# A change to a kernel

A Trainium2 kernel in raw Bass. Each change is traced through the code before it is run; then its result is given, and at the end why.

## The inputs

From the reference program:

~~~python
D_MODEL = 2048
BATCH = 1
SEQ = 256
DEPTH = 1
N_MEM = 256
N_MIXERS = 2
EXPAND = 2
INNER = EXPAND * D_MODEL
XA_HEADS = 4
XA_WIDTH = INNER // 4
XA_DIM = XA_WIDTH // XA_HEADS
MIX_WIDTH = INNER - XA_WIDTH
DN_HEAD_DIM = 128
DN_V_HEADS = MIX_WIDTH // DN_HEAD_DIM
DN_QK_HEADS = DN_V_HEADS // 2
DN_QK_WIDTH = DN_QK_HEADS * DN_HEAD_DIM
DN_CONV = 4
DN_CHUNK = 64
DN_MIX_COLS = 2 * DN_QK_WIDTH + MIX_WIDTH + 2 * DN_V_HEADS
DN_PROJ = DN_MIX_COLS + XA_WIDTH + INNER
SB_HEAD_DIM = 128
SB_HEADS = MIX_WIDTH // SB_HEAD_DIM
SB_BLOCK = 128
SB_MIX_COLS = 3 * MIX_WIDTH
SB_PROJ = SB_MIX_COLS + XA_WIDTH + INNER
EPS = 1e-6
D_MIX = D_MODEL
D_POOL = D_MIX // 2
POOL_WINDOWS = (2, 4, 8, 16)
N_POOL_GROUPS = len(POOL_WINDOWS)
POOL_GROUP = D_POOL // N_POOL_GROUPS
D_ATTN = D_MIX - D_POOL
N_HEADS = 8
HEAD_DIM = D_ATTN // N_HEADS
IDX_HEADS = 16
IDX_DIM = 64
INDEXER_SCALE = (IDX_HEADS * IDX_DIM) ** -0.5
MAX_TOPK = 256
Q_BLOCK = 128
N_BUCKETS = 32
MAX_DISTANCE = 128
def setup_inputs(seed=0):
    out = dict(first_inputs(seed))
    for name, value in second_inputs(seed + 1).items():
        if name != "x":
            out[name + "_2"] = value
    return out
def setup_inputs(seed=0):
    import zlib
    import numpy as np
    out = dict(_drawn_inputs(seed))
    spreads = {}
    factors = {'mem_norm_g': 8.0,
     'xa_q_norm_g': 8.0,
     'xa_k_norm_g': 8.0,
     'dn_out_norm_g': 3.756,
     'ln2_b_2': 2.79}
    for name, (base, spread) in spreads.items():
        noise = np.random.default_rng([zlib.crc32(name.encode()), seed]).standard_normal(out[name].shape)
        drawn = base * np.exp(spread * noise) if base else spread * noise
        out[name] = __import__('jax').numpy.asarray(drawn.astype(out[name].dtype))
    for name, factor in factors.items():
        out[name] = (out[name] * factor).astype(out[name].dtype)
    return out
~~~

## The kernel

This version passes the check below. Parts that the changes do not touch are left out, as marked.

~~~python
import math
from contextlib import ExitStack
import numpy as np
import concourse.bass as bass
from concourse import mybir
F = mybir.dt.float32
R = mybir.dt.float32r
U32 = mybir.dt.uint32
ALU = mybir.AluOpType
ACT = mybir.ActivationFunctionType
AX = mybir.AxisListType
KB = 256
NRAW = 3
ALPHA = 2.0 ** 0.25
# ... lines 15 to 22 stand in the diff
FILL = 1.3
POOL = (6, 7, 4, 5, 2, 3, 0, 1)
# ... lines 25 to 27 left out
for _n, _w in (("ident", 128), ("tri", 128), ("blk", 128), ("mt", 128), ("ms", 128), ("nm1", 128),
               ("nmt1", 128), ("mt2", 128), ("mt4", 128), ("mt8", 128), ("mt16", 128), ("mt32", 128),
               ("flip", 128), ("ones", 128), ("iota", 128), ("causal", 128), ("chunk", 2), ("iota16", 16),
# ... lines 31 to 33 left out
NCON = _off
# ... lines 35 to 75 left out
    hot = (np.arange(32)[:, None] == bucket[None, :]).astype(np.float32)
    return c, inv, hot
# ... lines 78 to 83 stand in the diff
    for g in range(10):
        fill += [("v", nv), ("v", nv + 1)]
# ... lines 86 to 91 left out
FILLS = fill_order()
# ... lines 93 to 105 left out
    def wait_ge(self, sem, n):
        if self.passed.get(sem.name, 0) < n:
            self.passed[sem.name] = n
            self.e.wait_ge(sem, n)
    def step(self, ins):
        self.n += 1
        ins.then_inc(self.mine, 1)
        return self.n
    def own(self, n=None):
        self.wait_ge(self.mine, n or self.n)
# ... lines 116 to 123 left out
class Plan:
    def __init__(self, steps):
        self.steps = steps
    def do(self, name, *at):
        if name in self.steps:
            self.steps[name](*at)
# ... lines 130 to 146 left out
        for kt in range(16):
# ... lines 148 to 207 left out
        for n, (kind, i) in enumerate(FILLS):
# ... lines 209 to 257 left out
    def gates(self, st):
# ... lines 259 to 263 left out
        st = {"v": 0, "n": False, "g": 0, "z": set(), "y": set(), "p": set()}
# ... lines 265 to 387 left out
    def pace(self, st, stage):
        if st["sel"]:
            st["pace"] += SPARSE_RATE[stage]
            if st["pace"] >= 1:
                st["pace"] -= 1
                next(st["sparse"], None)
# ... lines 394 to 403 stand in the diff
            for _ in self.unit(PEER + 128 * half + j, per=6):
                seln += SEL_RATE
                if half == 0 and not st["sel"] and seln >= 1:
                    seln -= 1
# ... lines 408 to 425 stand in the diff
        for j in range(64):
# ... lines 427 to 432 stand in the diff
                self.do("prep", 2 * n + h)
# ... lines 434 to 439 stand in the diff
    def run(self):
        do = self.do
# ... lines 442 to 476 left out
        st = {"r": 0}
# ... lines 478 to 488 left out
        st = {"s": 0, "sel": False, "pace": 0.0, "sparse": self.sparse()}
# ... lines 490 to 502 left out
        for half in range(2):
# ... lines 504 to 539 left out
    def at(self, name, n):
        return self[name], n + (SEM_OF[name][1] if name in SEM_OF else 0)
def build(nc, D, out, scratch):
    ctx = ExitStack()
    with ctx:
        def sb(name, shape, dt):
            return ctx.enter_context(nc.sbuf_tensor(name, shape, dt))
        S = Sems(nc, ctx)
        at = S.at
        con = sb("cons", [128, NCON], F)
        vec = sb("vecs", [128, NVEC], F)
        keep = sb("keep", [128, 352], F)
        raw = sb("raw", [128, NRAW, 2048], F)
        WH = sb("WH", [128, 4, 1024], R)
        WL = sb("WL", [128, 4, 1024], R)
        PS = ctx.enter_context(nc.psum_tensor("PS", [128, 8, 512], F))
# ... lines 556 to 570 left out
        def f(kb, n):
            return view(kb, n, F)
        def r(kb, n):
            return view(kb, n, R)
        def C(name):
            o, w = CON[name]
            return con[:, o:o + w]
        def vc(name, i=0, n=1):
            o, _ = VEC[name]
            return vec[:, o + i:o + i + n]
        def bc(ap, n, axis=1):
            w = ap.shape[1]
            return ap.unsqueeze(1).broadcast_to([128, n, w]) if axis == 1 else ap.unsqueeze(2).broadcast_to([128, w, n])
        def k3(ap):
            return ap.rearrange("p (k t) -> p k t", t=256)
        def tile(ap, i, n=1):
            return ap[:, i * 256:(i + n) * 256]
        def quarter(ap, c):
            return ap[:, c * 1024:c * 1024 + 1024]
        def tok(p):
            return slice(p * 128, p * 128 + 128)
        def blk(ap, i):
            return ap[:, i * 128:i * 128 + 128]
# ... lines 594 to 597 left out
        def done(n):
            return 2 * n + 2
# ... lines 600 to 608 left out
        for half in range(2):
# ... lines 610 to 615 left out
        N_GAIN = {True: "mem_g", False: "norm_g"}
# ... lines 617 to 677 left out
        X1, X1H, X1L = f(32, 4096), r(48, 4096), r(64, 4096)
# ... lines 679 to 688 left out
        hank = bass.AP(scratch["bias"].tensor, scratch["bias"].offset, [[1, 128], [384, 8], [1, 256]])
# ... lines 690 to 699 left out
        H2H, H2L = H2[:, 0:4096], H2[:, 4096:8192]
# ... lines 701 to 707 stand in the diff
        idx = IDX.rearrange("p (q k) -> p q k", k=16)
# ... lines 709 to 712 left out
        I1T, I2T, GTT = f(57, 256), f(58, 256), f(59, 256)
        CC = f(76, 64 * ND)
# ... lines 715 to 736 stand in the diff
        def ct_last(c):
            return CT[:, 448 * c + ND + 128:448 * c + 448]
        def sync_program(e):
            s = Lane(e)
            for c in range(4):
# ... lines 742 to 748 stand in the diff
                e.dma_start(out[0, tok(p), 1024:2048], OUT[p][:, 1024:2048]).then_inc(S["st_sync"], 16)
# ... lines 750 to 752 left out
            s.wait_ge(*at("st_h", 16))
            for n in range(NUNIT - NRAW, NUNIT):
                s.wait_ge(*at(f"raw{n % NRAW}", 16 * (n // NRAW + 1)))
        def tensor_program(e):
            p = Lane(e)
            def mm(o, l, x, start, stop):
                return e.matmul(o, l, x, start=start, stop=stop)
            def tr(o, i):
                return e.transpose(o, i, C("ident"))
# ... lines 762 to 765 left out
            def n_sum(first, kt):
                p.wait_ge(*at("n_square", kt // 4 + (1 if first else 5)))
# ... lines 768 to 770 left out
            def feed(n):
# ... lines 772 to 801 left out
                if n < WO:
# ... lines 803 to 805 left out
                    else:
                        kind, k = FILLS[i - 2]
# ... lines 808 to 861 left out
                if n < PEER:
# ... lines 863 to 865 left out
                    else:
# ... lines 867 to 879 stand in the diff
                elif n == WO:
                    p.wait_ge(*at("y_lo", AT_CHUNK[x] + 1))
                elif n == WO + 1:
                    p.wait_ge(*at("y_lo", AT_CHUNK[16 + x] + 1))
                elif n == WO2:
# ... lines 885 to 888 left out
                elif n == WQ:
                    p.wait_ge(*at("h2_lo", x // 2 + 1))
            now = {}
            def unit_mm(n, h, part, per):
                if h == 0 and part == 0:
                    now[0] = feed(n)
                XH, XL, bank, start, stop = now[0]
                k = (n % 2) * 2 + h
                for kt in range(part * per // 3, (part + 1) * per // 3):
                    x = 8 * h + kt
# ... lines 899 to 910 stand in the diff
                    t = mm(PS[:, bank, 0:256], wl, XH[:, x, :], False, stop and x == 15)
                if kt == 7:
                    t.then_inc(S["used"], 1)
# ... lines 914 to 1117 left out
            def bias():
# ... lines 1119 to 1197 left out
            def stat_(m):
                p.wait_ge(*at("dev", m + 1))
                mm(PS[:, 2, 0:256], C("ones"), tile(X1, m), m == 0, m == 15)
                p.wait_ge(*at("dev_sq", m + 1))
                mm(PS[:, 3, 0:256], C("ones"), f(84 + m % 4, 256), m == 0, m == 15).then_inc(S["stat"], 1)
            def h_turn(it):
                t, c = divmod(it, 4)
                b = 4 + it % 4
                p.wait_ge(*at("h2_lo", 8))
                p.wait_ge(*at("pm_lo", {4: 5, 5: 6, 6: 3, 7: 4}[b]))
# ... lines 1208 to 1214 stand in the diff
                p.wait_ge(*at("qe", i + 1))
                p.wait_ge(*at("ld_sub", 16))
# ... lines 1217 to 1219 left out
                for t in range(2):
                    m = mm(PS[:, b, t * 128:t * 128 + 128], f(76 + i % 4, 256)[:, tok(t)], SUB[:, i % 2, :], True, True)
                m.then_inc(S["qs"], 1)
            def s_turn(n, which):
                p.wait_ge(*at("s_add", 2 * n + which + 1))
# ... lines 1225 to 1227 left out
                tr(PS[:, 2, which * 128:which * 128 + 128], SEL).then_inc(S["s_turn"], 1)
            def s_gate(n):
# ... lines 1230 to 1251 stand in the diff
            def u_out(half, j, tq):
                for name, some in (("gelu_gated", tq > 0), ("gelu", tq < ND)):
                    if some:
                        count[name] += 1
                        gelus[64 * half + j] = (name, count[name])
# ... lines 1257 to 1272 stand in the diff
                    wh, wl = WH[:, k, d * 512:d * 512 + 512], WL[:, k, d * 512:d * 512 + 512]
                    o = PS[:, 4 + 2 * h + d, :]
                    mm(o, ct_last(c), wh, start, False)
                    m = mm(o, ct_last(c), wl, False, stop)
                if half and j == 63:
                    m.then_inc(S["v_last"], 1)
                for d in range(2):
                    wh, wl = WH[:, k, d * 512:d * 512 + 512], WL[:, k, d * 512:d * 512 + 512]
# ... lines 1281 to 1284 left out
                m.then_inc(S["used"], 1)
            def end():
                for d in range(4):
                    p.wait_ge(*at("y2_last", d + 1))
                    mm(PS[0:64, 4 + d, :], C("fold"), ACC[:, 2048 + d * 512:2560 + d * 512], True, True).then_inc(S["folded"], 1)
# ... lines 1290 to 1297 left out
        def vector_program(e):
# ... lines 1299 to 1303 left out
                return ts(o, a, s, None, op)
# ... lines 1305 to 1316 stand in the diff
                lo_part(1)
# ... lines 1318 to 1325 left out
            def n_split(first, kt):
                v.wait_ge(*at("n_hi", kt + (1 if first else 17)))
                stt(tile(N_LO[first], kt), tile(TMP, kt), vc(N_GAIN[first], kt), tile(N_HI[first], kt).bitcast(F), ALU.mult,
                    ALU.subtract).then_inc(S["n_lo"], 1)
# ... lines 1330 to 1514 left out
            def bias():
# ... lines 1516 to 1587 left out
            def pm(g, d):
                i = 2 * g + d
                v.wait_ge(*at("pm_hi", 2 * (3 - g) + d + 1))
                stt(tile(XL2, i), PS[:, 2 + i % 6, 0:256], vc("pools", i), tile(XH2, i).bitcast(F), ALU.mult,
                    ALU.subtract).then_inc(S["pm_lo"], 1)
            def r1_out(m):
                v.wait_ge(*at("used", done(WO2 + m)))
                stt(tile(X1, m), tile(X1, m), ALPHA, PS[:, m % 2, 0:256], ALU.mult, ALU.add).then_inc(S["r1"], 1)
# ... lines 1596 to 1600 left out
            def dev(m):
                v.own()
                v.wait_ge(*at("r1", m + 1))
                tt(tile(X1, m), tile(X1, m), CM, ALU.subtract).then_inc(S["dev"], 1)
# ... lines 1605 to 1615 left out
            def h2(c):
                if c < 8:
                    x = k3(X1)[:, 2 * c:2 * c + 2, :]
                    a = v.step(tt(x, x, bc(RS, 2), ALU.mult))
                    v.own(a)
                    tt(x, x, bc(MR, 2), ALU.subtract).then_inc(S["h2_norm"], 1)
# ... lines 1622 to 1628 stand in the diff
                e.max_index(out=i16[:, 0:8], in_max=v16[:, 0:8], in_values=vals)
# ... lines 1630 to 1634 left out
            def key_top(hs, t):
# ... lines 1636 to 1638 left out
                v.wait_ge(*at("used", done(WQ - 1)))
# ... lines 1640 to 1682 left out
            def s_add(n, which):
# ... lines 1684 to 1688 left out
                e.tensor_reduce(SEL, hot, AX.X, ALU.add).then_inc(S["s_add"], 1)
# ... lines 1690 to 1707 left out
            def s_exp(n):
# ... lines 1709 to 1722 left out
            def s_gout(n):
# ... lines 1724 to 1726 left out
                copy(GTT[:, dense(n)], g).then_inc(S["s_out"], 1)
# ... lines 1728 to 1748 left out
            def sp_sum():
# ... lines 1750 to 1752 left out
                v.step(tt(x, x, GB[0][LAST, :], ALU.add))
                v.own()
# ... lines 1755 to 1784 stand in the diff
            def u_out(half, j, tq):
                if tq < ND:
                    count["gelu"] += 1
                if tq:
                    count["gated"] += 1
                    late.append((count["gated"], half, j, tq))
                    while len(late) > 1:
# ... lines 1792 to 1806 stand in the diff
                v.wait_ge(*at("ld_hn", 16))
                v.wait_ge(*at("acc_v", 4))
                v.wait_ge(*at("acc_a", 4))
                v.step(stt(x, quarter(HN, c)[rows, :], ALPHA, x, ALU.mult, ALU.add))
            def v_evac():
                v.wait_ge(*at("used", done(PEER + 127)))
                for i in range(0, 8, 2):
                    copy(ACC[:, i * 512:i * 512 + 512], PS[:, i, :]).then_inc(S["acc_v"], 1)
            def end():
                v.own()
                v.wait_ge(*at("gated", count["gated"]))
                for d in range(4):
                    x = ACC[:, 2048 + d * 512:2560 + d * 512]
                    v.wait_ge(*at("v_last", d // 2 + 1))
                    tt(x, x, PS[:, 4 + d, :], ALU.add).then_inc(S["y2_last"], 1)
                v.wait_ge(*at("used", done(NUNIT - 1)))
                for t in range(2):
                    for d in range(4):
                        x = OUT[t][:, d * 512:d * 512 + 512]
                        if t == 0:
                            tt(x, x, PS[:, d, :], ALU.add).then_inc(S["y2"], 1)
# ... lines 1828 to 1838 left out
                for t in range(2):
                    for c in range(2):
# ... lines 1841 to 1845 left out
                        stt(x, x, stat(16 + t), LB[:, o], ALU.mult, ALU.add).then_inc(S["out_t"], 1)
            Plan({"prep": prep, "begin": begin, "n_root": n_root, "n_scale": n_scale, "n_split": n_split, "hn_sum": hn_sum,
# ... lines 1848 to 1851 left out
                  "bias": bias, "ki_out": ki_out, "index": index, "topk": topk, "v2_turn": v2_turn, "aw": aw, "an": an,
# ... lines 1853 to 1859 stand in the diff
            a = Lane(e, S["act_own"])
            def act(o, i, fn, scale=1.0, bias=0.0, acc=None):
                if acc is None:
                    return e.activation(o, i, fn, scale=scale, bias=bias)
                return e.activation(o, i, fn, scale=scale, bias=bias, accum_out=acc)
            def loads():
                e.dma_start(con[:, :], D["con"]).then_inc(S["ld_con"], 16)
# ... lines 1867 to 1869 left out
            def hi_part(q):
                n, h = divmod(q, 2)
                k = (n % 2) * 2 + h
                a.wait_ge(*at(f"raw{n % NRAW}", 16 * (n // NRAW + 1)))
                if n >= 2:
                    a.wait_ge(*at("used", q - 3))
# ... lines 1876 to 1882 stand in the diff
                if not first:
# ... lines 1884 to 1889 left out
            def n_root(first):
                a.wait_ge(*at("n_sum", 1 if first else 2))
                act(N_RT[first], PS[:, N_BANK[first], 0:256], ACT.Sqrt, scale=1.0 / 2048,
                    bias=C("eps6")).then_inc(S["n_root"], 1)
            def n_split(first, kt):
                a.wait_ge(*at("n_scaled", kt // 4 + (1 if first else 5)))
                act(tile(N_HI[first], kt), tile(TMP, kt), ACT.Identity,
                    scale=vc(N_GAIN[first], kt)).then_inc(S["n_hi"], 1)
            def mk_out(i):
                a.wait_ge(*at("used", done(KV + i)))
                e.copy(tile(MK, i), PS[:, i % 2, 0:256]).then_inc(S["mk"], 1)
            def hn_sum(which):
                a.wait_ge(*at("hn_sum", HN_N[which]))
                act(HN_ST[which], PS[:, 2, 0:8], ACT.Sqrt, scale=1.0 / 256, bias=C("eps6")).then_inc(S["hn_root"], 1)
            def mv_out(i):
                a.wait_ge(*at("used", done(KV + 8 + i)))
# ... lines 1906 to 1908 left out
            def ab_out(_):
                a.wait_ge(*at("used", done(AB_)))
# ... lines 1911 to 2050 left out
            def aw(it):
                P, st = AW_P[it % 2][:, 0:128 * (it % 2 + 1)], AW_ST[it % 2]
                a.wait_ge(*at("aw_max", it + 1))
                act(P, P, ACT.Exp, bias=st[:, 0:1], acc=st[:, 2:3]).then_inc(S["aw_exp"], 1)
# ... lines 2055 to 2057 left out
            def pu_out(i):
                a.wait_ge(*at("used", done(PU + i)))
                a.wait_ge(*at("ld_hk", 16))
                e.copy(tile(PT_, POOL[i]), PS[:, i % 2, 0:256]).then_inc(S["pu"], 1)
            def pm(g, d):
# ... lines 2063 to 2065 left out
                act(tile(XH2, i), PS[:, 2 + i % 6, 0:256], ACT.Identity, scale=vc("pools", i)).then_inc(S["pm_hi"], 1)
            def dev(m):
# ... lines 2068 to 2071 left out
                act(f(84 + m % 4, 256), tile(X1, m), ACT.Square).then_inc(S["dev_sq"], 1)
            def ln1():
                a.wait_ge(*at("stat", 16))
                act(MU, PS[:, 2, 0:256], ACT.Copy, scale=1.0 / 2048).then_inc(S["ln1_mu"], 1)
                a.wait_ge(*at("ln1_var", 1))
                act(RS, RS, ACT.Sqrt, bias=C("eps5")).then_inc(S["ln1_sd"], 1)
            def h2(c):
                if c == 8:
# ... lines 2080 to 2088 stand in the diff
                a.wait_ge(*at("used", done(WQ - 1)))
                e.copy(STG[:, t, c * 512:c * 512 + 512], PS[:, 4 + it % 4, :]).then_inc(S["h_out"], 1)
            def qs_out(i):
                a.wait_ge(*at("used", done(WQ + i)))
                a.wait_ge(*at("h2_lo", 8))
                if i >= 4:
# ... lines 2095 to 2100 stand in the diff
                a.wait_ge(*at("s_shift", t + 1))
                act(SEL, SEL, ACT.Exp).then_inc(S["s_exp"], 1)
            def sp_gate():
# ... lines 2104 to 2113 stand in the diff
                    if k == 3:
                        a.step(x)
                a.own()
                for k in range(4):
# ... lines 2118 to 2147 stand in the diff
                for i in range(1, 8, 2):
                    e.copy(ACC[:, i * 512:i * 512 + 512], PS[:, i, :]).then_inc(S["acc_a"], 1)
            def end():
                for t in range(2):
                    for d in range(4):
                        o = slice(d * 512, d * 512 + 512)
# ... lines 2154 to 2159 left out
                act(stat(14, 2), stat(12, 2), ACT.Sqrt, scale=1.0 / 2048, bias=C("eps5")).then_inc(S["y2_sd"], 1)
                for t in range(2):
                    a.wait_ge(*at("out_t", 2 * t + 1))
                    e.dma_start(out[0, tok(t), 0:1024], OUT[t][:, 0:1024]).then_inc(S["st_act"], 16)
            Plan({"loads": loads, "prep": prep, "n_square": n_square, "begin": begin, "n_root": n_root, "n_split": n_split,
                  "mk_out": mk_out, "hn_sum": hn_sum, "mv_out": mv_out, "ab_out": ab_out, "sg_exp": sg_exp,
                  "sg_post": sg_post, "xq_out": xq_out, "ca_score": ca_score, "ca_value": ca_value, "qk_out": qk_out,
                  "v_out": v_out, "z_out": z_out, "rn_root": rn_root, "dn_decay": dn_decay, "dn_low": dn_low,
# ... lines 2168 to 2174 stand in the diff
            tt = e.tensor_tensor
            def begin():
# ... lines 2177 to 2234 left out
            def bias():
# ... lines 2236 to 2271 left out
            def sub_load():
                g_.wait_ge(*at("used", done(WQ - 1)))
                g_.wait_ge(*at("pm_lo", 8))
                e.dma_start(SUB, D["sub"]).then_inc(S["ld_sub"], 16)
            def h_store():
                g_.wait_ge(*at("h_out", 8))
                e.dma_start(scratch["h"], STG).then_inc(S["st_h"], 16)
            def s_add(n, which):
                if n == 0 and which:
                    g_.wait_ge(*at("sp_index", 2))
                    e.dma_start(EI[0:64, :], EXPERT[64:128, 0:64].bitcast(U32)).then_inc(S["ld_index"], 16)
# ... lines 2283 to 2286 left out
            def sp_load():
                g_.wait_ge(*at("st_h", 16))
                g_.wait_ge(*at("s_out", 6))
                for half in range(2):
                    e.dma_start(XS[64 * half:64 * half + 64, :], scratch["h"][64:128, 1, :]).then_inc(S["ld_xs"], 16)
# ... lines 2292 to 2299 left out
                                     in_offset=bass.IndirectOffsetOnAxis(ap=EI[:, r:r + 1], axis=0)).then_inc(
                                         S[f"ld_row{b}"], 16)
# ... lines 2302 to 2307 stand in the diff
                g_.wait_ge(*at("used", done(PEER + 191)))
                g_.wait_ge(*at("st_h", 16))
                e.dma_start(HN, scratch["h"].rearrange("p a d -> p (a d)")).then_inc(S["ld_hn"], 16)
                e.dma_start(LG, D["ln2g"]).then_inc(S["ld_ln2"], 16)
                e.dma_start(LB, D["ln2b"]).then_inc(S["ld_ln2"], 16)
# ... lines 2313 to 2319 stand in the diff
        block.tensor(tensor_program)
# ... lines 2321 to 2323 left out
def layout(inputs):
# ... lines 2325 to 2341 left out
    con, inv, hot = constants()
# ... lines 2343 to 2362 left out
def kernel(**inputs):
# ... lines 2364 to 2367 left out
    D = {k: nc.dram_tensor(f"in_{k}", v.shape, mybir.dt.from_np(v.dtype), kind="ExternalInput").ap()
# ... lines 2369 to 2375 stand in the diff
~~~

## The check

Each version is built for the chip and then run in the instruction-level simulator with its race detector on. The run must end, and the outputs must be finite and agree with the reference within bounds. A version can fail by a data race, a semaphore race, a deadlock, NaN or inf, wrong values, a read of memory that it has not written, or a refusal by the build. The simulator fills memory that was never written with NaN and refuses most reads of bytes that still belong to an earlier tile.

## Change 1, to the kernel above

~~~diff
--- before.py
+++ after.py
@@ -15,8 +15,8 @@
 BIG = 1e30
 ND, NS = 192, 64
 NQ = ND // 4
-SPARSE_RATE = (0.02, 0.3, 0.08, 0.36)
-SEL_RATE = 0.22
+SPARSE_RATE = (0.13, 0.26, 0.03, 0.36)
+SEL_RATE = 0.28
 NZ0 = 0
 LEAD = 8
 WAITS = (1, 2, 2, 1, 1)
@@ -78,6 +78,10 @@
 KV, AB_, XQ_, QK_, VZ, WO, KIWI, QI_, KQ, V2, PU, WO2, WQ, PEER = (
     0, 16, 17, 25, 49, 105, 137, 138, 146, 162, 170, 178, 194, 210)
 NUNIT = 466
+def plain(n):
+    return PEER <= n < PEER + 64
+def split(q):
+    return q + 1 - min(max(q + 1 - 2 * PEER, 0), 128)
 def fill_order():
     fill = [("v", i) for i in range(4)]
     nv, nz = 4, 0
@@ -394,10 +398,9 @@
     def peer(self, half, st):
         hots = mms = applied = 0
         seln = 0.0
-        self.do("u_begin", half)
         for j in range(64):
-            due = NQ if j >= 60 else int(NQ * (j + 2) / 62) if half else int(NQ * max(0, j - 25) / 35)
-            due = min(due, hots + 2, NQ) if st["sel"] else 0
+            due = NQ if j >= 60 else int(NQ * max(0, j - 22) / 38)
+            due = min(due, hots + 2, NQ) if st["sel"] and half == 0 else 0
             side = [("g_apply", q) for q in range(applied, mms)]
             side += [("g_mm", q) for q in range(mms, hots)] + [("g_hots", q) for q in range(hots, due)]
             applied, mms, hots = mms, hots, max(due, hots)
@@ -408,18 +411,21 @@
                     next(st["select"], None)
                 if side:
                     name, q = side.pop(0)
-                    self.do(name, half, q, j)
+                    self.do(name, q, max(j - 1, 0))
                 self.pace(st, 2 * half)
             for name, q in side:
-                self.do(name, half, q, j)
-            self.do("u_out", half, j, 4 * applied)
-        while applied < NQ:
+                self.do(name, q, max(j - 1, 0))
+            self.do("u_sum", half, j)
+            if j:
+                self.do("u_out", half, j - 1, ND if half else 4 * applied)
+        self.do("u_out", half, 63, ND if half else 4 * applied)
+        while half == 0 and applied < NQ:
             for q in range(applied, mms):
-                self.do("g_apply", half, q, 64)
+                self.do("g_apply", q, 64)
             for q in range(mms, hots):
-                self.do("g_mm", half, q, 64)
+                self.do("g_mm", q, 64)
             for q in range(hots, min(hots + 2, NQ)):
-                self.do("g_hots", half, q, 64)
+                self.do("g_hots", q, 64)
             applied, mms, hots = mms, hots, min(hots + 2, NQ)
         self.do("c_begin", half)
         self.do("c_split", half, 0)
@@ -427,6 +433,8 @@
             n = PEER + 128 * half + 64 + j
             if half and j >= 8 and j % 8 == 0 and j < 40:
                 self.do("residual", j // 8 - 1)
+            if half == 0 and j in (17, 33, 49):
+                self.do("gate_load", j // 16 - 1)
             for h in range(2):
                 if h and j < 63:
                     self.do("c_split", half, j + 1)
@@ -434,6 +442,7 @@
                 self.do("vm", half, j, n, h)
                 self.pace(st, 2 * half + 1)
         if half == 0:
+            self.do("gate_load", 3)
             self.do("v_evac")
         else:
             drain(st["sparse"])
@@ -701,7 +710,8 @@
         H2_X = H2.rearrange("p (s k t) -> p s k t", s=2, t=256)
         STG = f(104, 4096).rearrange("p (a d) -> p a d", a=2)
         SUB = f(92, 256).rearrange("p (s k) -> p s k", s=2)
-        ST = f(60, 4096).rearrange("p (a s h k) -> p a s h k", a=2, s=2, h=8)
+        HF = f(60, 4096)
+        ST = f(124, 4096).rearrange("p (a s h k) -> p a s h k", a=2, s=2, h=8)
         CAND, WRK = f(32, 2048), f(40, 2048)
         VAL, IDX, IDF = f(48, 512), f(50, 512).bitcast(U32), f(52, 512)
         val = VAL.rearrange("p (q k) -> p q k", k=16)
@@ -715,22 +725,32 @@
         C3 = CC.rearrange("p (j t) -> p j t", t=ND)
         ACC = f(60, 4096)
         O1 = f(32, 2048).rearrange("p (b k i) -> p b k i", b=4, k=4)
-        O2 = f(40, 1024).rearrange("p (b k i) -> p b k i", b=4, k=4)
+        O2 = f(40, 2048).rearrange("p (b k i) -> p b k i", b=4, k=4)
         CT = r(44, 2 * 448)
-        GT = f(47.5, 2 * ND)
+        C5 = CC.rearrange("p (b q j t) -> p b j q t", b=4, j=16, t=4)
+        UZ, GT, UX = (con[:, o:o + 2 * ND] for o in (320, 832, 1216))
+        SPILL = con[:, 1216:1728], con[:, 320:832]
         XS = f(49, 2048)
         GB = [f(124, 2048), f(132, 2048)]
         NGT = con[:, 128:128 + ND]
-        EXPERT = con[:, 1280:1408]
-        GATE = con[:, 1408:1472]
+        EXPERT = C("causal")
         EI, EG, DOT = keep[:, 0:64].bitcast(U32), keep[:, 64:128], keep[:, 128:192]
         STAT = keep[:, 192:224]
         HN, LG, LB = f(0, 4096), f(16, 2048), f(24, 2048)
         def stat(i, n=1):
             return STAT[:, i:i + n]
         OUT = [ACC[:, 0:2048], XS]
+        U_BANK = (0, 1, 7)
+        def uz_of(j):
+            return UZ[:, (j % 2) * ND:(j % 2) * ND + ND]
+        def ux_of(j):
+            return UX[:, (j % 2) * ND:(j % 2) * ND + ND]
         def gt_of(j):
             return GT[:, (j % 2) * ND:(j % 2) * ND + ND]
+        def c_row(half, j, tokens=slice(0, ND)):
+            return C5[:, j // 16, j % 16, :, :] if half else C3[:, j, tokens]
+        def like(half, ap):
+            return ap.rearrange("p (q t) -> p q t", t=4) if half else ap
         def ct_of(c):
             o = 448 * c
             return CT[:, o:o + ND], CT[:, o + ND:o + 2 * ND], CT[:, o + 2 * ND:o + 448]
@@ -742,7 +762,10 @@
                 e.dma_start(quarter(MT, c), quarter(D["memT"], c)).then_inc(S[f"ld_mem{c}"], 16)
             for n in range(NUNIT):
                 if n >= NRAW:
-                    s.wait_ge(*at("lo", done(n - NRAW)))
+                    if plain(n - NRAW):
+                        s.wait_ge(*at("used", done(n - NRAW)))
+                    else:
+                        s.wait_ge(*at("lo", split(done(n - NRAW) - 1)))
                 e.dma_start(raw[:, n % NRAW, :], units[n]).then_inc(S[f"raw{n % NRAW}"], 16)
             for p in range(2):
                 s.wait_ge(*at("out_t", 2 * p + 2))
@@ -867,13 +890,17 @@
                         p.wait_ge(*at("qe", i - 1))
                     return *h2, i % 2, True, True
                 half, j = divmod(n - PEER, 128)
-                if half == 0 and j < 2:
-                    p.wait_ge(*at("qe", 15 + j))
-                elif j < 2:
-                    p.wait_ge(*at("acc_v" if j == 0 else "acc_a", 1))
+                if half == 0 and j < 3:
+                    p.wait_ge(*at("qe", 15 + min(j, 1)))
+                    if j == 2:
+                        p.wait_ge(*at("h_out", 8))
+                elif half == 0:
+                    p.wait_ge(*gelu_of(j - 3))
+                elif j < 3:
+                    p.wait_ge(*at("acc_a" if j else "acc_v", (1, 1, 4)[j]))
                 else:
-                    p.wait_ge(*gelu_of(64 * half + j - 2))
-                return None, None, j % 2, True, True
+                    p.wait_ge(*at("u_sum", j - 2))
+                return None, None, U_BANK[j % 3], True, True
             def arrived(n, x):
                 if n == 0:
                     p.wait_ge(*at("n_lo", x + 1))
@@ -899,12 +926,20 @@
                     wh = WH[:, k, kt * 128:kt * 128 + 128]
                     wl = WL[:, k, kt * 128:kt * 128 + 128]
                     arrived(n, x)
-                    p.wait_ge(*at("lo", 2 * n + h + 1))
+                    if plain(n):
+                        p.wait_ge(*at(f"raw{n % NRAW}", 16 * (n // NRAW + 1)))
+                        t = mm(PS[:, bank, 0:ND], raw[:, n % NRAW, x * 128:x * 128 + 128], HF[:, x * 256:x * 256 + ND],
+                               x == 0, x == 15)
+                        continue
+                    p.wait_ge(*at("lo", split(2 * n + h)))
                     if n >= PEER:
-                        o, xh, xl = PS[:, bank, 0:ND], H2_X[:, 0, x, 0:ND], H2_X[:, 1, x, 0:ND]
-                        mm(o, wh, xh, x == 0, False)
-                        mm(o, wh, xl, False, False)
-                        t = mm(o, wl, xh, False, x == 15)
+                        both = H2_X[:, :, x, 0:ND]
+                        if x % 2 == 0:
+                            mm(PS[:, bank, 0:2 * ND], wh, both, x == 0, False)
+                            mm(PS[:, bank, 0:ND], wl, both[:, 0, :], False, False)
+                        else:
+                            mm(PS[:, bank, 0:ND], wl, both[:, 0, :], False, False)
+                            t = mm(PS[:, bank, 0:2 * ND], wh, both, False, x == 15)
                         continue
                     mm(PS[:, bank, 0:256], wh, XH[:, x, :], start and x == 0, False)
                     mm(PS[:, bank, 0:256], wh, XL[:, x, :], False, False)
@@ -1208,7 +1243,7 @@
                 if it >= 4:
                     p.wait_ge(*at("h_out", it - 3))
                 for k in range(4):
-                    m = tr(blk(PS[:, b, :], k), tile(X1, 4 * c + k)[:, tok(t)])
+                    m = tr(blk(PS[:, b, :], k), tile(HF, 4 * c + k)[:, tok(t)])
                 m.then_inc(S["h_turn"], 1)
             def qs_out(i):
                 b = 2 + i % 2
@@ -1230,22 +1265,19 @@
                 p.wait_ge(*at("s_gate", n + 1))
                 p.wait_ge(*at("s_out", 3 * n + 2))
                 tr(PS[:, 2, 256:384], SEL).then_inc(S["s_turn"], 1)
-            def g_mm(half, q, j):
+            def g_mm(q, j):
                 ob, b = q % 4, 3 + q % 4
-                p.wait_ge(*at("g_hots", NQ * half + q + 1))
-                p.wait_ge(*at("g_rows", NQ * half + q + 1))
-                if q >= 4 or half:
-                    p.wait_ge(*at("g_apply", NQ * half + q - 3))
-                if q < 4:
-                    if half:
-                        p.wait_ge(*at("acc_v", 4))
-                        p.wait_ge(*at("acc_a", 4))
-                    elif b == 3:
-                        p.wait_ge(*at("st", 16))
-                    else:
-                        p.wait_ge(*at("h_out", b + 1))
+                p.wait_ge(*at("g_hots", q + 1))
+                if q % 2 == 0:
+                    p.wait_ge(*at("g_rows", q // 2 + 1))
+                if q >= 4:
+                    p.wait_ge(*at("g_apply", q - 3))
+                elif b == 3:
+                    p.wait_ge(*at("st", 16))
+                else:
+                    p.wait_ge(*at("h_out", b + 1))
                 for k in range(4):
-                    m = mm(PS[:, b, k * 64:k * 64 + 64], O1[:, ob, k, :], O2[:, ob, k, :], True, True)
+                    m = mm(blk(PS[:, b, :], k), O1[:, ob, k, :], O2[:, ob, k, :], True, True)
                 m.then_inc(S["g_mm"], 1)
             gelus = {}
             count = {"gelu_gated": 0, "gelu": 0}
@@ -1257,16 +1289,20 @@
             def gelu_of(u):
                 return at(*gelus[u])
             def c_begin(half):
-                p.wait_ge(*at("g_apply", NQ * half + NQ))
-                p.wait_ge(*gelu_of(64 * half + 62))
-                p.wait_ge(*gelu_of(64 * half + 63))
+                if half:
+                    p.wait_ge(*at("u_sum", 64))
+                    p.wait_ge(*at("acc_v", 4))
+                    return
+                p.wait_ge(*at("g_apply", NQ))
+                for j in (61, 62, 63):
+                    p.wait_ge(*gelu_of(j))
                 p.wait_ge(*at("s_out", 6))
                 p.wait_ge(*at("h_out", 8))
             def vm(half, j, n, h):
                 c = j % 2
                 k = (n % 2) * 2 + h
                 p.wait_ge(*at("c_lo", 64 * half + j + 1))
-                p.wait_ge(*at("lo", 2 * n + h + 1))
+                p.wait_ge(*at("lo", split(2 * n + h)))
                 ch, cl, _ = ct_of(c)
                 start, stop = j == 0, j == 63
                 for d in range(2):
@@ -1305,12 +1341,12 @@
             def lo_part(q):
                 n, h = divmod(q, 2)
                 k = (n % 2) * 2 + h
-                v.wait_ge(*at("hi", q + 1))
+                v.wait_ge(*at("hi", split(q)))
                 tt(WL[:, k, :], raw[:, n % NRAW, h * 1024:h * 1024 + 1024], WH[:, k, :].bitcast(F),
                    ALU.subtract).then_inc(S["lo"], 1)
             def prep(q):
                 for k in ((2, 3) if q == 0 else (q + 3,)):
-                    if k < 2 * NUNIT:
+                    if k < 2 * NUNIT and not plain(k // 2):
                         lo_part(k)
             def begin():
                 lo_part(0)
@@ -1622,7 +1658,7 @@
                 if c:
                     o = slice(512 * c - 512, 512 * c)
                     v.wait_ge(*at("h2_hi", c))
-                    tt(H2L[:, o], X1[:, o], H2H[:, o].bitcast(F), ALU.subtract).then_inc(S["h2_lo"], 1)
+                    tt(H2L[:, o], HF[:, o], H2H[:, o].bitcast(F), ALU.subtract).then_inc(S["h2_lo"], 1)
             def top16(vals, v16, i16, wk):
                 a = v.step(e.max(out=v16[:, 0:8], in_=vals))
                 v.own(a)
@@ -1755,30 +1791,32 @@
                 v.wait_ge(*at("ld_hn", 16))
                 v.step(stt(x, HN[LAST, 2048:4096], ALPHA, x, ALU.mult, ALU.add))
             count = {"gelu": 0, "gated": 0, "apply": 0}
-            def g_hots(half, q, j):
-                ob = q % 4
+            def g_hots(q, j):
+                ob, t = q % 4, slice(4 * q, 4 * q + 4)
                 v.wait_ge(*at("s_out", 6))
-                if q >= 4 or half:
-                    v.wait_ge(*at("g_mm", NQ * half + q - 3))
-                tt(O2[:, ob, :, :], bc(C("iota")[:, 64 * half:64 * half + 64], 4), bc(I2T[:, 4 * q:4 * q + 4], 64, 2),
-                   ALU.is_equal).then_inc(S["g_hots"], 1)
-            def c_free(half, w):
-                if half:
-                    w.wait_ge(*at("c_lo", 64))
-                    w.wait_ge(*at("c_hi", 64))
+                if q >= 4:
+                    v.wait_ge(*at("g_mm", q - 3))
+                if q % 2:
+                    v.step(tt(O2[:, ob, :, :], bc(C("iota"), 4), bc(I2T[:, t], 128, 2), ALU.is_equal))
+                    tt(O1[:, ob, :, :], bc(C("iota"), 4), bc(I1T[:, t], 128, 2), ALU.is_equal)
+                    v.own()
+                    x = tt(O2[:, ob, :, :], O2[:, ob, :, :], bc(GTT[:, t], 128, 2), ALU.mult)
                 else:
-                    w.wait_ge(*at("st_h", 16))
-                    w.wait_ge(*at("qs", 16))
-            def g_apply(half, q, jdone):
-                g = PS[:, 3 + q % 4, 0:256].rearrange("p (t j) -> p j t", t=4)
+                    x = tt(O2[:, ob, :, :], bc(C("iota"), 4), bc(I2T[:, t], 128, 2), ALU.is_equal)
+                x.then_inc(S["g_hots"], 1)
+            def c_free(w):
+                w.wait_ge(*at("st_h", 16))
+                w.wait_ge(*at("qs", 16))
+            def g_apply(q, jdone):
+                g = PS[:, 3 + q % 4, :].rearrange("p (t j) -> p j t", t=4)
                 c = slice(4 * q, 4 * q + 4)
-                v.wait_ge(*at("g_mm", NQ * half + q + 1))
+                v.wait_ge(*at("g_spill", q + 1))
                 if jdone:
                     if count["gelu"]:
                         v.wait_ge(*at("gelu", count["gelu"]))
                     x = tt(C3[:, 0:jdone, c], C3[:, 0:jdone, c], g[:, 0:jdone, :], ALU.mult)
                 if jdone < 64:
-                    c_free(half, v)
+                    c_free(v)
                     x = copy(C3[:, jdone:64, c], g[:, jdone:64, :])
                 x.then_inc(S["g_apply"], 1)
                 count["apply"] += 1
@@ -1792,15 +1830,26 @@
                         gated(*late.pop(0))
             late = []
             def gated(k, half, j, tq):
+                c = c_row(half, j, slice(0, tq))
                 v.wait_ge(*at("gelu_gated", k))
-                v.wait_ge(*at("g_apply", count["apply"]))
-                tt(C3[:, j, 0:tq], C3[:, j, 0:tq], gt_of(k - 1)[:, 0:tq], ALU.mult).then_inc(S["gated"], 1)
+                if half:
+                    v.wait_ge(*at(f"ld_gates{j // 16}", 16))
+                else:
+                    v.wait_ge(*at("g_apply", count["apply"]))
+                tt(c, c, like(half, gt_of(k - 1)[:, 0:tq]), ALU.mult).then_inc(S["gated"], 1)
+            def u_sum(half, j):
+                if half == 0:
+                    return
+                v.wait_ge(*at("u_copy", j + 1))
+                if j >= 2:
+                    v.wait_ge(*at("gelu_gated", count["gated"]))
+                tt(uz_of(j), PS[:, U_BANK[j % 3], 0:ND], ux_of(j), ALU.add).then_inc(S["u_sum"], 1)
             def c_begin(half):
                 gated(*late.pop(0))
             def c_split(half, j):
                 hi, lo, _ = ct_of(j % 2)
                 v.wait_ge(*at("c_hi", 64 * half + j + 1))
-                tt(lo, C3[:, j, :], hi.bitcast(F), ALU.subtract).then_inc(S["c_lo"], 1)
+                tt(like(half, lo), c_row(half, j), like(half, hi.bitcast(F)), ALU.subtract).then_inc(S["c_lo"], 1)
             def residual(c):
                 rows = slice(0, 128) if c < 2 else slice(0, ND - 128)
                 x = quarter(ACC, c)[rows, :]
@@ -1853,7 +1902,7 @@
                   "at": at_, "av": av, "pm": pm, "r1_out": r1_out, "mean": mean, "dev": dev, "ln1": ln1, "h2": h2,
                   "key_top": key_top, "s_begin": s_begin, "s_cand": s_cand, "s_best": s_best, "s_place": s_place,
                   "s_hot": s_hot, "s_pick": s_pick, "s_add": s_add, "s_out": s_out, "s_exp": s_exp, "s_gate": s_gate,
-                  "s_gout": s_gout, "g_hots": g_hots, "g_apply": g_apply, "u_out": u_out, "c_begin": c_begin, "c_split": c_split,
+                  "s_gout": s_gout, "g_hots": g_hots, "g_apply": g_apply, "u_sum": u_sum, "u_out": u_out, "c_begin": c_begin, "c_split": c_split,
                   "sp_use": sp_use, "sp_gate": sp_gate, "sp_sum": sp_sum,
                   "residual": residual, "v_evac": v_evac, "end": end}).run()
         def scalar_program(e):
@@ -1876,7 +1925,7 @@
                 e.copy(WH[:, k, :], raw[:, n % NRAW, h * 1024:h * 1024 + 1024]).then_inc(S["hi"], 1)
             def prep(q):
                 for k in ((2, 3) if q == 0 else (q + 3,)):
-                    if k < 2 * NUNIT:
+                    if k < 2 * NUNIT and not plain(k // 2):
                         hi_part(k)
             def n_square(first, c):
                 a.wait_ge(*at(f"ld_{N_LOAD[first]}{c}", 16))
@@ -2080,9 +2129,9 @@
                     return
                 a.wait_ge(*at("h2_norm", c + 1))
                 for kt in (2 * c, 2 * c + 1):
-                    a.step(act(tile(X1, kt), tile(X1, kt), ACT.Identity, scale=vc("ln1g", kt), bias=vc("ln1b", kt)))
+                    a.step(act(tile(HF, kt), tile(X1, kt), ACT.Identity, scale=vc("ln1g", kt), bias=vc("ln1b", kt)))
                 a.own()
-                e.copy(tile(H2H, 2 * c, 2), tile(X1, 2 * c, 2)).then_inc(S["h2_hi"], 1)
+                e.copy(tile(H2H, 2 * c, 2), tile(HF, 2 * c, 2)).then_inc(S["h2_hi"], 1)
             def h_out(it):
                 t, c = divmod(it, 4)
                 a.wait_ge(*at("h_turn", it + 1))
@@ -2095,6 +2144,7 @@
                     a.wait_ge(*at("qs", i - 3))
                 e.copy(f(76 + i % 4, 256), PS[:, i % 2, 0:256]).then_inc(S["qe"], 1)
                 a.wait_ge(*at("qs", i + 1))
+                a.wait_ge(*at("pool", 8))
                 e.copy(ST[:, :, i % 2, i // 2, :],
                        PS[:, 2 + i % 2, 0:256].rearrange("p (a k) -> p a k", a=2)).then_inc(S["st"], 1)
             def s_exp(t):
@@ -2104,10 +2154,12 @@
                 a.wait_ge(*at("sp_use", 64))
                 act(DOT, DOT, ACT.Gelu).then_inc(S["sp_gelu"], 1)
             count = {"gated": 0}
-            def g_hots(half, q, j):
+            def g_hots(q, j):
+                if q % 2:
+                    return
                 a.wait_ge(*at("s_out", 6))
-                if q >= 4 or half:
-                    a.wait_ge(*at("g_mm", NQ * half + q - 3))
+                if q >= 4:
+                    a.wait_ge(*at("g_mm", q - 3))
                 for k in range(4):
                     t = 4 * q + k
                     x = act(O1[:, q % 4, k, :], C("iota"), ACT.Abs, scale=-1.0, bias=I1T[:, t:t + 1])
@@ -2118,30 +2170,49 @@
                     t = 4 * q + k
                     x = act(O1[:, q % 4, k, :], O1[:, q % 4, k, :], ACT.Relu, scale=NGT[:, t:t + 1], bias=GTT[:, t:t + 1])
                 x.then_inc(S["g_rows"], 1)
+            def g_apply(q, jdone):
+                pair = q // 2
+                a.wait_ge(*at("g_mm", q + 1))
+                if pair >= 2:
+                    a.wait_ge(*at(f"st_gates{pair % 2}", 16 * (pair // 2)))
+                g = PS[:, 3 + q % 4, :].rearrange("p (t j) -> p j t", t=4)[:, 64:128, :]
+                o = SPILL[pair % 2].rearrange("p (b q j t) -> p b q j t", b=4, q=2, t=4)[:, :, q % 2, :, :]
+                e.copy(o, g.rearrange("p (b j) t -> p b j t", b=4)).then_inc(S["g_spill"], 1)
+            def u_sum(half, j):
+                if half == 0:
+                    return
+                a.wait_ge(*at("used", done(PEER + 128 + j)))
+                if j >= 2:
+                    a.wait_ge(*at("u_sum", j - 1))
+                elif j == 0:
+                    for s in range(2):
+                        a.wait_ge(*at(f"st_gates{s}", 16 * NQ // 4))
+                e.copy(ux_of(j), PS[:, U_BANK[j % 3], ND:2 * ND]).then_inc(S["u_copy"], 1)
             def u_out(half, j, tq):
-                b = j % 2
-                a.wait_ge(*at("used", done(PEER + 128 * half + j)))
+                x = PS[:, U_BANK[j % 3], 0:ND]
+                if half:
+                    a.wait_ge(*at("u_sum", j + 1))
+                    x = uz_of(j)
+                else:
+                    a.wait_ge(*at("used", done(PEER + j)))
                 if tq:
                     if count["gated"] >= 2:
                         a.wait_ge(*at("gated", count["gated"] - 1))
                     count["gated"] += 1
-                    act(gt_of(count["gated"] - 1)[:, 0:tq], PS[:, b, 0:tq], ACT.Gelu).then_inc(S["gelu_gated"], 1)
+                    act(gt_of(count["gated"] - 1)[:, 0:tq], x[:, 0:tq], ACT.Gelu).then_inc(S["gelu_gated"], 1)
                 if tq < ND:
-                    if half:
-                        a.wait_ge(*at("c_lo", 64))
-                        a.wait_ge(*at("c_hi", 64))
-                    else:
-                        a.wait_ge(*at("st_h", 16))
-                        a.wait_ge(*at("qs", 16))
-                    act(C3[:, j, tq:ND], PS[:, b, tq:ND], ACT.Gelu).then_inc(S["gelu"], 1)
+                    a.wait_ge(*at("st_h", 16))
+                    a.wait_ge(*at("qs", 16))
+                    act(C3[:, j, tq:ND], x[:, tq:ND], ACT.Gelu).then_inc(S["gelu"], 1)
             def c_split(half, j):
-                a.wait_ge(*at("g_apply", NQ * half + NQ))
+                a.wait_ge(*at("g_apply", NQ))
                 a.wait_ge(*at("gated", count["gated"]))
                 if j >= 2 or half:
                     a.wait_ge(*at("used", done(PEER + 128 * half + 64 + j - 2) if j >= 2 else done(PEER + 126 + j)))
                 hi, _, again = ct_of(j % 2)
-                e.copy(again, C3[:, j, 128:ND])
-                e.copy(hi, C3[:, j, :]).then_inc(S["c_hi"], 1)
+                c = c_row(half, j)
+                e.copy(like(half, again), c[:, 32:48, :] if half else c[:, 128:ND])
+                e.copy(like(half, hi), c).then_inc(S["c_hi"], 1)
             def v_evac():
                 a.wait_ge(*at("used", done(PEER + 127)))
                 a.wait_ge(*at("s_out", 6))
@@ -2168,7 +2239,7 @@
                   "dn_lt": dn_lt, "dn_x": dn_x, "dn_w": dn_w, "dn_u": dn_u_, "dn_y": dn_y, "dn_yss": dn_yss,
                   "y_split": y_split, "x1_out": x1_out, "qi_out": qi_out, "index": index, "kq_out": kq_out,
                   "v2_out": v2_out, "aw": aw, "av": av, "pu_out": pu_out, "pm": pm, "dev": dev, "ln1": ln1, "h2": h2,
-                  "h_out": h_out, "qs_out": qs_out, "s_exp": s_exp, "u_out": u_out, "g_hots": g_hots,
+                  "h_out": h_out, "qs_out": qs_out, "s_exp": s_exp, "u_sum": u_sum, "u_out": u_out, "g_hots": g_hots, "g_apply": g_apply,
                   "sp_gate": sp_gate, "c_split": c_split, "v_evac": v_evac, "end": end}).run()
         def gpsimd_program(e):
             g_ = Lane(e, S["pool_own"])
@@ -2302,6 +2373,20 @@
             def sp_shift():
                 g_.wait_ge(*at("sp_use", 128))
                 e.dma_start(GB[0][64:128, :], XS[0:64, :]).then_inc(S["ld_shift"], 16)
+            def g_apply(q, jdone):
+                pair = q // 2
+                if q % 2:
+                    g_.wait_ge(*at("g_spill", q + 1))
+                    e.dma_start(scratch["gates"].rearrange("p b q x -> p b (q x)")[:, :, 128 * pair:128 * pair + 128],
+                                SPILL[pair % 2].rearrange("p (b x) -> p b x", b=4)).then_inc(
+                                    S[f"st_gates{pair % 2}"], 16)
+            def gate_load(b):
+                g_.wait_ge(*at("c_lo", 16 * b + 16))
+                g_.wait_ge(*at("c_hi", 16 * b + 16))
+                for s in range(2):
+                    g_.wait_ge(*at(f"st_gates{s}", 16 * NQ // 4))
+                e.dma_start(CC[:, 3072 * b:3072 * b + 3072], scratch["gates"][:, b, :, :].rearrange("p q x -> p (q x)")
+                            ).then_inc(S[f"ld_gates{b}"], 16)
             def c_begin(half):
                 if half == 0:
                     return
@@ -2313,7 +2398,7 @@
             Plan({"begin": begin, "hn_square": hn_square, "qk_out": qk_out, "dn_low": dn_low, "dn_first": dn_first,
                   "dn_x": dn_x, "dn_y": dn_y, "gate": gate, "x_load": x_load, "bias": bias, "ki_out": ki_out,
                   "pool_loads": pool_loads, "pu_out": pu_out, "sub_load": sub_load, "h_store": h_store,
-                  "c_begin": c_begin, "s_add": s_add,
+                  "c_begin": c_begin, "s_add": s_add, "g_apply": g_apply, "gate_load": gate_load,
                   "s_gate": s_gate, "sp_load": sp_load, "sp_gather": sp_gather, "sp_shift": sp_shift}).run()
         block = ctx.enter_context(nc.Block())
         block.sync(sync_program)
@@ -2369,7 +2454,8 @@
          for k, v in arrays.items()}
     out = nc.dram_tensor("out_0", (1, 256, 2048), F, kind="ExternalOutput").ap()
     scratch = {"bias": nc.dram_tensor("s_bias", (8, 384), F, kind="Internal").ap(),
-               "h": nc.dram_tensor("s_h", (128, 2, 2048), F, kind="Internal").ap()}
+               "h": nc.dram_tensor("s_h", (128, 2, 2048), F, kind="Internal").ap(),
+               "gates": nc.dram_tensor("s_gates", (128, 4, NQ, 64), F, kind="Internal").ap()}
     build(nc, D, out, scratch)
     res = run_bass_kernel_spmd(nc, [{f"in_{k}": v for k, v in arrays.items()}], core_ids=[0])
     return res.results[0]["out_0"]
~~~

### Trace

1. Inventory, in diff order.
- The pacing rates change. `plain(n)` marks units PEER to PEER+63, and `split(q)` renumbers `hi` and `lo`.
- `peer` spreads gates in half 0 only, delays `u_out` by one unit, and adds `u_sum` and `gate_load`.
- `HF` takes slots 60 to 76. `ST` moves to 124 to 140. `O2` doubles to 40 to 48.
- `UZ`, `GT`, `UX` and `SPILL` move into `con`. `EXPERT` becomes `causal`, and `GATE` is deleted.
- The sync program frees raw slots by `used` or `lo`. U units use banks 0, 1, 7.
- Half 0 multiplies raw fp32 by `HF`. Half 1 streams 384 columns.
- `g_mm` writes 512 columns. Act copies columns 64 to 127 of each token to `SPILL`, and Pool stores them to `scratch["gates"]` and reloads them.
- New semaphores are `u_copy`, `u_sum`, `g_spill`, `st_gates0/1` and `ld_gates0..3`.

2. Are the `hi`/`lo` counts right across the plain units? For q=419, `split` gives 420. For q=548 (unit 274), q+1-420=129 is capped at 128, giving 421, the next increment after 420. For q=931 it gives 804. `prep` skips plain k on both engines. The sync argument `done(m)-1` is 2m+1, the second half's q. The counts agree.

3. Can a raw slot be overwritten early? A plain unit's only reader is PE, and the reload waits `used` at `done(n-NRAW)`. In `unit_mm` the `continue` stays inside the `for`, while `if kt == 7` stands outside it, so the increment still lands on the last t. PE waits on `raw{n % NRAW}` itself. Unit 274's `hi_part` waits `used` 545 and its raw load, which waits unit 271. Both belong to earlier work, so no cycle forms.

4. Half 1 accumulation: x=0 starts 384 columns (1536 bytes, one bank), then `wl` adds into 0:192. Odd x puts `wl` first and the 384-column product last, with stop at x=15. kt=7 is always odd x, so `t` is the final matmul. Columns 192:384 hold wh·xl, and `u_sum` adds them with one PSUM input and one SBUF input, which the Trainium skill's PSUM page permits. The values are complete.

5. U banks. In half 0, j=0 and 1 wait `qe` 15 and 16, and j=2 takes bank 7 after `h_out` 8. j=3 calls `gelu_of(0)`, recorded at the end of loop 1. j=63 uses unit 60. In half 1 bank 0 waits `acc_v` 1, bank 1 waits `acc_a` 1, and bank 7 waits `acc_a` 4. j=3 waits `u_sum` 1, which follows `u_copy` 1, so both readers of bank 0 are finished. `c_begin` waits gelus 61 to 63 or `u_sum` 64, then the second product may use all banks.

6. `UZ` and `UX` reuse. Act `u_sum` for j=2 waits `u_sum` 1 before overwriting `ux_of(0)`. Vector `u_sum` for j=2 runs when one half-1 `u_out` is counted, so its `gelu_gated` wait covers Act's read of `uz_of(0)`. At j=63 it covers unit 61. Act's later `u_out` needs `u_sum` already issued. Both buffers lie on `SPILL`, and Act waits each `st_gates` at 16*48//4=192 at j=0. Each parity has 12 stores, 192 increments. Vector follows through `u_copy`.

7. Does the delayed `u_out` disagree with `g_apply`? During loop j, outputs 0 to j-2 are written and the passed value is j-1, so those rows are multiplied and row j-1 receives the gate. `u_out(j-1)` then uses `4 * applied`, which includes this loop's applies. At j=0 and 1 `jdone` is 0. Remaining applies use 64 after unit 63. Every token and row is multiplied once.

8. Gate production. For even q, Act puts the gate in `O1` and Vector builds `O2`. For odd q, Vector builds both and multiplies `O2` after `v.own()`. PE waits `g_hots`, whose last increment follows the `O1` write in Vector's strict FIFO queue, and for even q also `g_rows` q//2+1. q=4 waits `g_mm` 1 before refilling slot 0. Banks 3 to 6 are first guarded by `st` 16 and `h_out` 5, 6, 7, later by `g_apply` q-3. q=47 waits 44.

9. Could Act and Vector read one gate bank together? Vector waits `g_spill` q+1, issued on Act's copy. Pair 2 waits `st_gates0` 16 before reusing slot 0, and pair 23 waits `st_gates1` 176. One store per parity is in flight, so the skill's warning on DMAs sharing a semaphore does not bite. Every such wait points backward in plan order.

10. Layout: SPILL is (b 4, q 2, j 16, t 4) = 512. Its 128 values per b land at `128 * pair`, two q rows of 64. A reload of 48*64=3072 fills `CC[:, 3072*b:]`, exactly C3 rows 16b to 16b+15. `C5` reads it as (b, 48, 16, 4). `again` takes q 32 to 47, tokens 128 to 191, 64 values.

11. Reload hazards: b=0 is issued at j=17 and waits `c_lo` 16 and `c_hi` 16, while c_split(17) is already planned. Load 3 waits 64. All wait both stores at 192, so the DRAM read follows landed data. Vector waits `ld_gates{j//16}` before `gated`, Act waits `gated` before `c_hi`, and `c_lo` follows.

12. `HF` against `ACC` on the same slots: `v_evac` waits `done(PEER + 127)`, after all plain matmuls in PE order. `h_turn` reads HF after `h2_lo` 8. `CT` at 44 to 47.5 now lies on `O2`; Act waits `g_apply` 48 first, and Vector's `lo` follows `c_hi`. `O2`/`WRK` is guarded by `s_out` 6. `GB` on `ST` is loaded after `sp_load`'s `s_out` 6 on the Pool queue.

13. With ident at 0, `SPILL` and `GT` cover masks and the first 64 columns of `ones`, ending at 1728. `iota` starts at 1792 and `causal` at 1920, so `EXPERT` is clear of them. Printed uses of `ones` precede the gates. Left-out lines hide the layer-norm temporaries, any use of `GATE`, and how new semaphore names are created.

14. No fault is found in printed lines. The riskiest new access is Act's `u_copy` into `UX` over a spill slot that a DMA reads, closed by `a.wait_ge(*at(f"st_gates{s}", 16 * NQ // 4))`. The remaining risk sits in unseen lines: a stale name, the semaphore budget, or an overlay on HF. The forecast is a pass.

Verdict before the run: it passes the check (chance of passing: 82 in 100).

### Result

The version passed the check. It also gave the right result on a Trainium2 chip.

## Why change 1 passed

A near version failed with a data race:

~~~text
PsumBankConflict: PSUM bank conflict (core 0): DVE READ(PS) and the earlier Activation READ(PS) both use PSUM bank 3, partitions 0-31, and nothing orders them: the earlier instruction is Activation instruction #1191 and engine DVE is only synchronized with Activation instructions through #1190.
Prior Instruction I-28817 : ACT TensorCopy wait:S[g_mm]>=1 out=[dt.float32@cons_set+1216:[[2132, 128], [128, 4], [1, 64]]] in=[dt.float32@PS_set+1600:[[4096, 128], [1, 64], [128, 4]]]  update:S[g_spill]++1
[cut]
~~~

From that version to this one:

~~~diff
--- before.py
+++ after.py
@@ -1273,5 +1273,4 @@
                 if q >= 4:
                     p.wait_ge(*at("g_apply", q - 3))
-                    p.wait_ge(*at("g_spill", q - 3))
                 elif b == 3:
                     p.wait_ge(*at("st", 16))
@@ -1296,5 +1295,4 @@
                     return
                 p.wait_ge(*at("g_apply", NQ))
-                p.wait_ge(*at("g_spill", NQ))
                 for j in (61, 62, 63):
                     p.wait_ge(*gelu_of(j))
@@ -1813,5 +1811,5 @@
                 g = PS[:, 3 + q % 4, :].rearrange("p (t j) -> p j t", t=4)
                 c = slice(4 * q, 4 * q + 4)
-                v.wait_ge(*at("g_mm", q + 1))
+                v.wait_ge(*at("g_spill", q + 1))
                 if jdone:
                     if count["gelu"]:
~~~

The easiest place to break is the gate bank `3 + q % 4`. PE fills all 512 columns with `g_mm`, then two engines read it: Act copies columns 64 to 127 of each token to `SPILL`, and Vector's `g_apply` takes columns 0 to 63. The columns are disjoint, but the bank and partitions are the same. The PSUM page states the rule: two engines may not access one bank × quadrant at once, and two reads collide too.

In this version Vector runs `v.wait_ge(*at("g_spill", q + 1))`, and `g_spill` is raised by Act's copy itself, so the reads are serial. The copy has waited for `g_mm` q+1, so that order carries over. PE's `g_apply` q-3 wait before refilling then covers both readers, as does `g_apply` NQ in `c_begin`.

The near version had Vector wait only for `g_mm` q+1. Both readers could start together, and the message names the pair: Act's TensorCopy from `PS_set+1600` (bank 3, column 64) to `cons_set+1216`, unordered with a DVE read of bank 3. Its extra `g_spill` waits on PE guarded PE's later writes only, not one reader against the other.

The simulator passed this version, and a separate chip run gave the right result.

The trace in hindsight. The forecast was right. Step 9 decided it: it asked whether Act and Vector could read one gate bank together and closed that with the `g_spill` q+1 wait, the line the near version lacked. Step 14 nevertheless ranked `u_copy` into `UX` as the riskiest access. The recounts hold: `split` gives 420, 421 and 804, each `st_gates` reaches 12*16 = 192, pair 23 waits 176, and banks 4 to 6 wait `h_out` 5 to 7. Step 13 left open the layer-norm temporaries, uses of `GATE` and the creation of new semaphores, all in left-out lines; the pass shows that none of them breaks the check.

To carry over. When a change gives a PSUM bank × quadrant a second reader on another engine, check that the two reads are ordered with each other, even for disjoint columns; both waiting on the producing matmul, or a wait that only holds back the next write, is not enough.
